# A change to a kernel

A Trainium2 kernel in Tile. Each change is traced through the code before it is run; then its result is given, and at the end why.

## The inputs

From the reference program:

~~~python
D_MODEL = 1024
BATCH = 1
SEQ = 1024
DEPTH = 2
N_MIXERS = 2
N_HEADS = 16
HEAD_DIM = D_MODEL // N_HEADS
CONV_WIDTH = 3
BRANCHES = ((128, 1), (512, 4), (2048, 16))
NUM_BUCKETS = 32
MAX_DISTANCE = 2048
D_FF = ((8 * D_MODEL // 3 + 255) // 256) * 256
EPS = 1e-6
NEG_INF = -1e30
kernel_name = "hybrid_shortconv_dilated_attn_swiglu"
_drawn_inputs = setup_inputs
def setup_inputs(seed: int = 0) -> dict:
    key = jax.random.key(seed)
    ks = jax.random.split(key, 14)
    n_conv = (DEPTH + 1) // 2
    n_attn = DEPTH // 2
    f32 = jnp.float32
    nrm = lambda k, shape, scale: jax.random.normal(k, shape, f32) * scale
    return {
        "x": nrm(ks[0], (BATCH, SEQ, D_MODEL), 1.0),
        "mix_norm": 1.0 + nrm(ks[1], (DEPTH, D_MODEL), 0.05),
        "ffn_norm": 1.0 + nrm(ks[2], (DEPTH, D_MODEL), 0.05),
        "final_norm": 1.0 + nrm(ks[3], (D_MODEL,), 0.05),
        "conv_w_in": nrm(ks[4], (n_conv, D_MODEL, 3 * D_MODEL), D_MODEL ** -0.5),
        "conv_kernel": nrm(ks[5], (n_conv, CONV_WIDTH, D_MODEL), CONV_WIDTH ** -0.5),
        "conv_w_out": nrm(ks[6], (n_conv, D_MODEL, D_MODEL), D_MODEL ** -0.5),
        "attn_w_qkv": nrm(ks[7], (n_attn, D_MODEL, 3 * D_MODEL), D_MODEL ** -0.5),
        "attn_w_out": nrm(ks[8], (n_attn, D_MODEL, D_MODEL), D_MODEL ** -0.5),
        "rel_bias": nrm(ks[9], (NUM_BUCKETS, N_HEADS), 0.2),
        "ffn_w_gate": nrm(ks[10], (DEPTH, D_MODEL, D_FF), D_MODEL ** -0.5),
        "ffn_w_up": nrm(ks[11], (DEPTH, D_MODEL, D_FF), D_MODEL ** -0.5),
        "ffn_w_down": nrm(ks[12], (DEPTH, D_FF, D_MODEL), D_FF ** -0.5),
    }
def setup_inputs(seed=0):
    import zlib
    import numpy as np
    out = dict(_drawn_inputs(seed))
    spreads = {}
    factors = {'rel_bias': 3.245}
    for name, (base, spread) in spreads.items():
        noise = np.random.default_rng([zlib.crc32(name.encode()), seed]).standard_normal(out[name].shape)
        drawn = base * np.exp(spread * noise) if base else spread * noise
        out[name] = __import__('jax').numpy.asarray(drawn.astype(out[name].dtype))
    for name, factor in factors.items():
        out[name] = (out[name] * factor).astype(out[name].dtype)
    return out
~~~

## The kernel

This version passes the check below. Parts that the changes do not touch are left out, as marked.

~~~python
import math
from contextlib import ExitStack
import numpy as np
import concourse.bass as bass
import concourse.tile as tile
from concourse import bass_isa, mybir
from concourse._compat import with_exitstack
F32 = mybir.dt.float32
F32R = mybir.dt.float32r
AF = mybir.ActivationFunctionType
ALU = mybir.AluOpType
PSUM = bass.MemoryType.PSUM
DRAM = bass.MemoryType.DRAM
S = 1024
D = 1024
DF = 2816
H = 16
KT = D // 128
FT = DF // 128
HALF = 512
NPAIR = H // 2
EPS = 1e-6
NEG = -1e30
# ... lines 24 to 29 stand in the diff
L1 = 15 * A1 + 16
L2 = 3 * A2 + 64
G0 = N1
G3 = G0 + N2
NG = G3 + 64
def t5_bucket(dist):
    exact = NBUCKET // 2
    df = np.maximum(dist, 1).astype(np.float32)
    large = exact + (np.log(df / np.float32(exact)) / np.float32(math.log(MAXDIST / exact))
                     * np.float32(NBUCKET - exact)).astype(np.int32)
    return np.where(dist < exact, dist, np.minimum(large, NBUCKET - 1))
def bucket_rows():
    oh = np.zeros((NBUCKET + 1, NG), np.float32)
    def put(col, steps, dilation, ok):
        oh[t5_bucket(np.array(steps * dilation))[()] if ok else NBUCKET, col] = 1.0
    for f in range(N1):
        e, a = f // A1 - 15, f % A1 - 7
        d = 16 * a + e
        put(N1 - 1 - f, d, 1, 0 <= d <= 128)
    for f in range(N2):
        e, a = f // A2 - 3, f % A2 - 31
        d = 4 * a + e
        put(G0 + N2 - 1 - f, d, 4, 0 <= d <= 128)
    for a in range(64):
        put(G3 + 63 - a, a, 16, True)
    return oh
def view(t, off, dims):
    return bass.AP(tensor=t.tensor, offset=t.offset + off, ap=[t.ap[0]] + [list(d) for d in dims])
@with_exitstack
def trunk(ctx: ExitStack, tc: tile.TileContext, x, gains_in, cwi, ck, cwo, wqkv, wo, relb,
          wg, wu, wd, oneh, ident, out):
    nc = tc.nc
    consts = ctx.enter_context(tc.tile_pool(name="consts", bufs=1))
    pages = ctx.enter_context(tc.tile_pool(name="pages", bufs=1))
    psum = ctx.enter_context(tc.tile_pool(name="psum", bufs=8, space=PSUM))
# ... lines 65 to 141 stand in the diff
        for i, k in enumerate(ks):
# ... lines 143 to 159 stand in the diff
    class Norm:
# ... lines 161 to 254 stand in the diff
        nc.vector.memset(rel, NEG)
        nc.gpsimd.dma_start(rel[:NBUCKET], relb)
        t = [page("t0"), page("t1")]
        for c0, c1 in ((0, 512), (512, G0), (G0, G0 + 512), (G0 + 512, NG)):
            w, g = c1 - c0, int(c0 >= G0)
            oh = half_page("oh")
            nc.gpsimd.dma_start(oh[:NBUCKET + 1, :w], oneh[:, c0:c0 + w])
            b = bank()
            nc.tensor.matmul(b[:H, :w], rel, oh[:NBUCKET + 1, :w], start=True, stop=True)
            nc.vector.tensor_copy(t[g][:H, c0 - g * G0:c1 - g * G0], b[:H, :w])
        c0 = N2 - 1 - (3 * A2 + 31 + 63)
        b2, b3 = t[1][:H, c0:c0 + 64], t[1][:H, N2:N2 + 64]
        d, m = half_page("d"), half_page("m")
        d, m = d[:H, :64], m[:H, :64]
        nc.vector.tensor_tensor(out=m, in0=b2, in1=b3, op=ALU.max)
        nc.vector.tensor_tensor(out=d, in0=b2, in1=b3, op=ALU.min)
        nc.vector.tensor_tensor(out=d, in0=d, in1=m, op=ALU.subtract)
        nc.scalar.activation(d, d, AF.Exp)
        nc.scalar.activation(d, d, AF.Ln, bias=1.0)
        nc.vector.tensor_tensor(out=b2, in0=m, in1=d, op=ALU.add)
        nc.gpsimd.dma_start(tables[:, 0:G0], t[0][:H, :G0])
        nc.gpsimd.dma_start(tables[:, G0:G3], t[1][:H, :N2])
    def load_bias(h):
        t = scope["pool"].tile([128, L1 + L2], F32, name="bias", tag="bias", bufs=2)
        base = tables.offset + h * G3
        for r4 in range(4):
            nc.sync.dma_start(t[32 * r4:32 * r4 + 32, 0:L1],
                              bass.AP(tensor=tables.tensor, offset=base + A1 * r4, ap=[[4 * A1, 4], [1, 8], [1, L1]]))
# ... lines 283 to 293 stand in the diff
        in_class = lambda t, off=0: view(t, off, [[32, 4], [128, 4], [1, 32]])
        def class_dst(t, h):
            return view(t, h * HALF, [[128, 4], [32, 4], [1, 32]])
        def to_blocks(dst, src):
            for h in range(2):
                nc.gpsimd.tensor_copy(view(dst, h * HALF, [[128, 4], [8, 16], [1, 8]]),
# ... lines 300 to 312 stand in the diff
                        nc.vector.tensor_tensor(out=class_dst(VT[p], h), in0=in_class(b),
                                                in1=in_class(norm.rstd, h * HALF), op=ALU.mult)
                        if h == 1:
                            VB[p] = page("vb")
                            to_blocks(VB[p], VT[p])
                    elif part == 1:
                        if h == 0:
                            KS[p] = page("ka", F32R), page("kb", F32R)
                        ka, kb = KS[p]
                        t = half_page("kf")
                        nc.vector.tensor_tensor(out=class_dst(t, 0), in0=in_class(b),
                                                in1=in_class(norm.rstd, h * HALF), op=ALU.mult)
                        nc.scalar.activation(ka[0:64, s], t[0:64], AF.Copy)
                        nc.scalar.activation(kb[64:128, s], t[64:128], AF.Copy)
                        nc.vector.tensor_tensor(out=ka[64:128, s], in0=t[0:64], in1=ka[0:64, s], op=ALU.subtract)
                        nc.vector.tensor_tensor(out=kb[0:64, s], in0=t[64:128], in1=kb[64:128, s], op=ALU.subtract)
                        if h == 1:
                            KB[p] = page("kba", F32R), page("kbb", F32R)
                            to_blocks(KB[p][0], ka)
                            to_blocks(KB[p][1], kb)
                    else:
                        if h == 0:
                            QS[p] = page("qa", F32R), page("qb", F32R)
                            QLO[p] = page("ql", F32R)
                        qa, qb = QS[p]
                        t = half_page("qf")
                        nc.vector.scalar_tensor_tensor(t, b, 0.125, norm.rstd[:, s], op0=ALU.mult, op1=ALU.mult)
                        for d in (0, 64):
                            nc.scalar.activation(qa[d:d + 64, s], t[0:64], AF.Copy)
                            nc.scalar.activation(qb[d:d + 64, s], t[64:128], AF.Copy)
                        nc.vector.tensor_tensor(out=QLO[p][0:64, s], in0=t[0:64], in1=qa[0:64, s], op=ALU.subtract)
                        nc.vector.tensor_tensor(out=QLO[p][64:128, s], in0=t[64:128], in1=qb[64:128, s], op=ALU.subtract)
                    yield
        def transposes(p):
            v, vb = VT.pop(p), VB.pop(p)
            for g in range(4):
                b = bank()
                for i in range(4):
                    u = 4 * g + i
                    src = (vb if u < 8 else v)[:, u % 8 * 128:u % 8 * 128 + 128]
                    nc.tensor.transpose(b[:, i * 128:(i + 1) * 128], src, eye)
                for a in range(2):
                    nc.scalar.activation(vx[:, 4 * g:4 * g + 4, 128 * a:128 * a + 64],
                                         view(b, 64 * a, [[128, 4], [1, 64]]), AF.Copy)
                yield
        def scores(p, a, st):
            ks, qs = KS[p][a], QS[p][a]
            part = slice(64 * a, 64 * a + 64)
            kb, q2 = KB[p][a], QLO[p][part]
            bias = st["bias"]
            lf, lh, ld, lp = page("lf"), half_page("lh"), page("ld"), page("lp")
            st.update(lf=lf, lh=lh, ld=ld, lp=lp)
            def mm(o, k, u, qoff, qdims):
                k = k[:, u * 128:u * 128 + 128]
                nc.tensor.matmul(o, k, view(qs, qoff, qdims), start=True, stop=False)
                nc.tensor.matmul(o, k[part], view(q2, qoff, qdims), start=False, stop=True)
            kd = [[128, 4], [1, 32]]
            for c in range(2):
                b = bank()
                for i in range(2):
                    r4 = 2 * c + i
                    mm(b[:, 256 * i:256 * i + 256], ks, r4, r4 * 32, [[512, 2], [128, 4], [1, 32]])
                for ih in range(2):
                    nc.vector.tensor_tensor(out=view(lf, ih * HALF + 64 * c, [[128, 4], [32, 2], [1, 32]]),
                                            in0=view(b, 128 * ih, [[32, 4], [256, 2], [1, 32]]),
                                            in1=view(bias, L1 + L2 - 1 - 32 * ih, [[-A2, 4], [0, 2], [-1, 32]]),
                                            op=ALU.add)
                yield
            b = bank()
            for r4 in range(4):
                mm(b[:, 128 * r4:128 * r4 + 128], ks, 4 + r4, HALF + r4 * 32, kd)
            nc.vector.tensor_tensor(out=view(lh, 0, [[128, 4], [32, 4], [1, 32]]),
                                    in0=view(b, 0, [[32, 4], [128, 4], [1, 32]]),
                                    in1=view(bias, L1 + L2 - 1, [[-A2, 4], [0, 4], [-1, 32]]), op=ALU.add)
            m = page("m")
            st["m"] = m
            nc.vector.tensor_tensor(out=m[:, HALF:], in0=lf[:, HALF:], in1=lh, op=ALU.max)
            yield
            for j in range(0, 8, 2):
                b = bank()
                for i in range(2):
                    jj = j + i
                    if jj < 7:
                        mm(b[:, 256 * i:256 * i + 256], kb, jj,
                           blk(jj), [[blk(jj + 1) - blk(jj), 2], [32, 16], [1, 8]])
                    else:
                        mm(b[:, 256:384], kb, jj, blk(jj), [[32, 16], [1, 8]])
                nc.vector.tensor_tensor(out=view(ld, blk(j), [[32, 16], [8, 2], [1, 8]]),
                                        in0=view(b, 0, [[8, 16], [256, 2], [1, 8]]),
                                        in1=view(bias, L1 - 1, [[-A1, 16], [0, 2], [-1, 8]]), op=ALU.add)
                n = 2 if j < 6 else 1
                step = blk(j + 2) - blk(j + 1) if n == 2 else 8
                nc.vector.tensor_tensor(out=view(lp, blk(j + 1), [[32, 16], [step, n], [1, 8]]),
                                        in0=view(b, 128, [[8, 16], [256, n], [1, 8]]),
                                        in1=view(bias, L1 - 1 - 8, [[-A1, 16], [0, n], [-1, 8]]), op=ALU.add)
                if j == 2:
                    nc.vector.tensor_tensor(out=m[:, :HALF], in0=lf[:, :HALF], in1=ld[:, :HALF], op=ALU.max)
                    q = lambda t: view(t, 8, [[32, 16], [1, 24]])
                    nc.vector.tensor_tensor(out=q(m), in0=q(m), in1=q(lp), op=ALU.max)
                yield
            nc.vector.tensor_tensor(out=m[:, HALF:], in0=m[:, HALF:], in1=ld[:, HALF:], op=ALU.max)
            nc.vector.tensor_tensor(out=m[:, HALF:], in0=m[:, HALF:], in1=lp[:, HALF:], op=ALU.max)
            mb = page("mb")
            st["mb"] = mb
            nc.gpsimd.partition_all_reduce(mb, m, 128, bass_isa.ReduceOp.max)
            yield
        def softmax(st):
            lf, lh, ld, lp, mb = (st[n] for n in ("lf", "lh", "ld", "lp", "mb"))
            for dst, m in ((lf, mb), (lh, mb[:, HALF:]), (ld, mb),
                           (view(lp, 8, [[32, 16], [1, 24]]), view(mb, 8, [[32, 16], [1, 24]])),
                           (lp[:, HALF:], mb[:, HALF:])):
                nc.vector.tensor_tensor(out=dst, in0=dst, in1=m, op=ALU.subtract)
                nc.scalar.activation(dst, dst, AF.Exp)
                yield
        def values(p, a, st):
            lf, lh, ld, lp = (st[n] for n in ("lf", "lh", "ld", "lp"))
            acc = [bank(), bank()]
            kd = [[128, 4], [1, 32]]
            b1 = [[32, 16], [1, 8]]
            def mm(ih, off, dims, u, rhs, first=False, last=False):
                nc.tensor.matmul(view(acc[ih], off, dims), vx[:, u, 64 * a:64 * a + 128], rhs,
                                 start=first, stop=last)
            for ih in range(2):
                for r4 in range(4):
                    mm(ih, r4 * 32, kd, 8 + r4, view(lf, ih * HALF + r4 * 32, kd), first=r4 == 0)
                    if r4 % 2:
                        yield
            for r4 in range(4):
                mm(1, r4 * 32, kd, 12 + r4, view(lh, r4 * 32, kd))
                if r4 % 2:
                    yield
            for j in range(8):
                off = (j % 4) * 8
                mm(j // 4, off, b1, j, view(ld, blk(j), b1), last=False)
                if j:
                    mm(j // 4, off, b1, j - 1, view(lp, blk(j), b1), last=j % 4 == 3)
                yield
            o, z = st["o"], st["z"]
            n0 = slice(64 * a, 64 * a + 64)
            z0 = slice(64 - 64 * a, 128 - 64 * a)
            for ih in range(2):
                s = slice(ih * HALF, (ih + 1) * HALF)
                nc.scalar.activation(z[n0, s], acc[ih][z0], AF.Copy)
# ... lines 456 to 462 stand in the diff
            yield from softmax(st[0])
            yield "gap"
            yield from softmax(st[1])
            yield from values(p, 0, st[0])
            yield from values(p, 1, st[1])
            nc.vector.reciprocal(z, z)
            nc.vector.tensor_tensor(out=o, in0=o, in1=z, op=ALU.mult)
            nc.gpsimd.dma_start(odram[p], o)
        def merge(a, b, na, nb):
            ia = ib = 0
            da = db = False
            while not (da and db):
                if not da and (db or ia * nb <= ib * na):
                    da = next(a, StopIteration) is StopIteration
                    ia += 1
# ... lines 478 to 500 stand in the diff
            X[n] = None
        run(qkv(0, first=True))
        run(transposes(0))
        for p in range(NPAIR):
            if p < NPAIR - 1:
# ... lines 506 to 550 stand in the diff
        return w.reshape(k // 128, 128, n // 128, 128).transpose(2, 1, 0, 3).reshape(n // 128, 128, k)
    def cols(v):
        return v.reshape(-1, KT, 128).transpose(2, 0, 1)
    x = i["x"][0].T.reshape(D, 2, 32, 16).transpose(0, 1, 3, 2).reshape(KT, 128, S)
    gains = np.concatenate([i["mix_norm"], i["ffn_norm"], i["final_norm"][None]], 0)
    return dict(
        x=x, gains=cols(gains),
        conv_w_in=tiles(i["conv_w_in"][0]),
        conv_kernel=i["conv_kernel"][0].reshape(3, KT, 128).transpose(2, 1, 0),
        conv_w_out=tiles(i["conv_w_out"][0]),
        attn_w_qkv=tiles(i["attn_w_qkv"][0]), attn_w_out=tiles(i["attn_w_out"][0]),
        rel_bias=i["rel_bias"],
        ffn_w_gate=np.stack([tiles(w) for w in i["ffn_w_gate"]]),
        ffn_w_up=np.stack([tiles(w) for w in i["ffn_w_up"]]),
        ffn_w_down=np.stack([tiles(w) for w in i["ffn_w_down"]]),
        one_hot=bucket_rows(), identity=np.eye(128, dtype=np.float32),
    )
def kernel(**inputs):
    import concourse.bacc as bacc
    from concourse.bass_utils import run_bass_kernel_spmd
    nc = bacc.Bacc("TRN2", target_bir_lowering=False, num_devices=1)
    arrays, aps = {}, {}
    for name, a in layouts({k: np.asarray(v) for k, v in inputs.items()}).items():
        arrays[f"in_{name}"] = np.ascontiguousarray(a)
        aps[name] = nc.dram_tensor(f"in_{name}", a.shape, mybir.dt.from_np(a.dtype), kind="ExternalInput").ap()
    out = nc.dram_tensor("out_0", (KT, 128, S), F32, kind="ExternalOutput").ap()
    with tile.TileContext(nc) as tc:
        trunk(tc, aps["x"], aps["gains"], aps["conv_w_in"], aps["conv_kernel"],
# ... lines 579 to 582 left out
    return np.ascontiguousarray(got.reshape(D, 2, 16, 32).transpose(1, 3, 2, 0).reshape(1, S, D))
~~~

## The check

Each version is built for the chip and then run in the instruction-level simulator with its race detector on. The run must end, and the outputs must be finite and agree with the reference within bounds. A version can fail by a data race, a semaphore race, a deadlock, NaN or inf, wrong values, a read of memory that it has not written, or a refusal by the build. The simulator fills memory that was never written with NaN and refuses most reads of bytes that still belong to an earlier tile. Tile gives a tile its slot at its first write; tiles of one tag take their slots in the order in which the code first writes them, while other ready work may be reordered; a deadlock over slots is found when the kernel is built.

## Change 1, to the kernel above

~~~diff
--- before.py
+++ after.py
@@ -24,6 +24,7 @@
 NBUCKET = 32
 MAXDIST = 2048
 CHUNKS = (6, 6, 5, 5)
+PAGES = 42
 A1, E1 = 23, 31
 A2, E2 = 95, 7
 N1, N2 = A1 * E1, A2 * E2
@@ -65,77 +66,112 @@
     dram = ctx.enter_context(tc.tile_pool(name="dram", bufs=1, space=DRAM))
     ctx.enter_context(tc.manual_schedule())
     def page(name, dt=F32):
-        return pages.tile([128, 1024], dt, name=name, tag="page", bufs=45)
+        return pages.tile([128, 1024], dt, name=name, tag="page", bufs=PAGES)
     scope = {}
     def half_page(name, dt=F32):
         return scope["pool"].tile([128, 512], dt, name=name, tag="half", bufs=scope["halves"])
     def bank():
         return psum.tile([128, 512], F32, name="bank", tag="bank")
+    def half(h):
+        return slice(h * HALF, (h + 1) * HALF)
     gains = consts.tile([128, 5, KT], F32)
     taps = consts.tile([128, KT, 3], F32)
     ones = consts.tile([128, 128], F32)
     eye = consts.tile([128, 128], F32)
     eps = consts.tile([128, 1], F32)
     zcol = consts.tile([128, 2, 1], F32)
-    slabs = []
-    def slab(key, src):
-        slabs.append((key, src))
+    def split(src, dst=None):
+        w = src.shape[1]
+        if dst is None:
+            if w <= HALF:
+                t = page("w", F32R)
+                dst = t[:, :w], t[:, HALF:HALF + w]
+            else:
+                dst = page("w_hi", F32R)[:, :w], page("w_lo", F32R)[:, :w]
+        hi, lo = dst
+        nc.scalar.activation(hi, src, AF.Copy)
+        nc.vector.tensor_tensor(out=lo, in0=src, in1=hi, op=ALU.subtract)
+        return hi, lo
+    raw_src, raw_tile, raw_state = [], {}, [0]
+    ops, made, op_state = [], {}, [0, 0]
+    def load_raw(upto):
+        while raw_state[0] < min(upto + 1, len(raw_src)):
+            i = raw_state[0]
+            raw_tile[i] = page("raw")
+            nc.sync.dma_start(raw_tile[i][:, :raw_src[i].shape[1]], raw_src[i])
+            raw_state[0] += 1
+    def get_raw(i, ahead=2):
+        load_raw(i + ahead)
+        return raw_tile[i]
+    def ensure(upto):
+        while op_state[0] < min(upto + 1, len(ops)):
+            made[op_state[0]] = ops[op_state[0]][1]()
+            op_state[0] += 1
+    def take(key, ahead=1):
+        i = op_state[1]
+        assert ops[i][0] == key, (ops[i][0], key)
+        ensure(i + ahead)
+        op_state[1] += 1
+        return made.pop(i)
+    def add_slab(key, src):
+        i = len(raw_src)
+        raw_src.append(src)
+        ops.append((key, lambda: split(get_raw(i)[:, :src.shape[1]])))
+    def add_pair(u, src0, src1):
+        i = len(raw_src)
+        raw_src.extend((src0, src1))
+        t = {}
+        def combo(a, b, op):
+            c = half_page("combo")
+            nc.vector.tensor_tensor(out=c, in0=a, in1=b, op=op)
+            return c
+        a11 = lambda: get_raw(i)[:, :HALF]
+        a12 = lambda: get_raw(i)[:, HALF:]
+        a21 = lambda: get_raw(i + 1)[:, :HALF]
+        a22 = lambda: get_raw(i + 1)[:, HALF:]
+        def s2():
+            t["s1"] = combo(a21(), a22(), ALU.add)
+            t["s2"] = combo(t["s1"], a11(), ALU.subtract)
+            return split(t["s2"])
+        make = {
+            1: lambda: split(a11()), 2: lambda: split(a12()), 6: s2, 5: lambda: split(t.pop("s1")),
+            7: lambda: split(combo(a11(), a21(), ALU.subtract)), 4: lambda: split(a22()),
+            3: lambda: split(combo(a12(), t.pop("s2"), ALU.subtract)),
+        }
+        return {m: (("m", u, m), f) for m, f in make.items()}
     for j in range(KT):
         for part in (1, 2, 0):
-            slab(("ci", j, part), cwi[part * KT + j])
+            add_slab(("ci", j, part), cwi[part * KT + j])
         if j % 4 == 3:
             for n in range(KT):
-                slab(("co", j // 4, n), cwo[n][:, (j - 3) * 128:(j + 1) * 128])
+                add_slab(("co", j // 4, n), cwo[n][:, (j - 3) * 128:(j + 1) * 128])
+    def ffn_order():
+        order = [(0, 1), (0, 2), (1, 1), (1, 2)]
+        for u in range(FT):
+            order += [(u, 6), (u, 5), (u, 7)]
+            if 1 <= u < FT - 1:
+                order += [(u + 1, 1), (u + 1, 2)]
+            order += [(u, 4), (u, 3)]
+        return order
     def ffn_slabs(i):
+        units = []
+        for u in range(FT):
+            w = (wg, wu)[u % 2][i]
+            units.append(add_pair((i, u), w[u - u % 2], w[u - u % 2 + 1]))
+        ops.extend(units[u][m] for u, m in ffn_order())
         f0 = 0
         for c, nf in enumerate(CHUNKS):
-            for f in range(f0, f0 + nf):
-                slab(("g", i, f), wg[i, f])
-                slab(("u", i, f), wu[i, f])
             for n in range(KT):
-                slab(("d", i, c, n), wd[i, n][:, f0 * 128:(f0 + nf) * 128])
+                add_slab(("d", i, c, n), wd[i, n][:, f0 * 128:(f0 + nf) * 128])
             f0 += nf
     ffn_slabs(0)
     for p in range(NPAIR):
         for part in (2, 1, 0):
-            slab(("qkv", p, part), wqkv[part * KT + p])
+            add_slab(("qkv", p, part), wqkv[part * KT + p])
     for g in range(2):
         for n in range(KT):
-            slab(("ao", g, n), wo[n][:, g * 512:(g + 1) * 512])
+            add_slab(("ao", g, n), wo[n][:, g * 512:(g + 1) * 512])
     ffn_slabs(1)
-    raws, ready = {}, {}
-    state = {"raw": 0, "prep": 0, "use": 0}
-    AHEAD_RAW, AHEAD = 3, 1
-    def load_raw():
-        i = state["raw"]
-        if i >= len(slabs):
-            return
-        key, src = slabs[i]
-        raws[i] = page("raw")
-        nc.sync.dma_start(raws[i][:, :src.shape[1]], src)
-        state["raw"] += 1
-    def split(raw, w, name):
-        hi, lo = page(name + "_hi", F32R), page(name + "_lo", F32R)
-        nc.scalar.activation(hi[:, :w], raw[:, :w], AF.Copy)
-        nc.vector.tensor_tensor(out=lo[:, :w], in0=raw[:, :w], in1=hi[:, :w], op=ALU.subtract)
-        return hi, lo
-    def prep():
-        i = state["prep"]
-        if i >= len(slabs):
-            return
-        while state["raw"] <= min(i, len(slabs) - 1):
-            load_raw()
-        ready[i] = split(raws.pop(i), slabs[i][1].shape[1], "w")
-        state["prep"] += 1
-    def weights(key):
-        i = state["use"]
-        assert slabs[i][0] == key, (slabs[i][0], key)
-        while state["prep"] <= min(i + AHEAD, len(slabs) - 1):
-            prep()
-        while state["raw"] < min(i + AHEAD_RAW + 1, len(slabs)):
-            load_raw()
-        state["use"] += 1
-        return ready.pop(i)
     def product(w, ks, acts, banks):
         whi, wlo = w
         n = len(ks)
@@ -143,17 +179,24 @@
             ahi, alo = acts[k]
             a = slice(i * 128, (i + 1) * 128)
             first, last = i == 0, i == n - 1
-            for h in banks:
-                s = slice(h * HALF, (h + 1) * HALF)
-                nc.tensor.matmul(banks[h], whi[:, a], ahi[:, s], start=first, stop=False)
-                nc.tensor.matmul(banks[h], whi[:, a], alo[:, s], start=False, stop=False)
-                nc.tensor.matmul(banks[h], wlo[:, a], ahi[:, s], start=False, stop=last)
+            for (c0, c1), b in banks.items():
+                s = slice(c0, c1)
+                b = b[:, :c1 - c0]
+                nc.tensor.matmul(b, whi[:, a], ahi[:, s], start=first, stop=False)
+                nc.tensor.matmul(b, whi[:, a], alo[:, s], start=False, stop=False)
+                nc.tensor.matmul(b, wlo[:, a], ahi[:, s], start=False, stop=last)
             yield
-    def run(gen):
-        for _ in gen:
+    def run(*gens):
+        for _ in zip(*gens):
             pass
+        for g in gens:
+            for _ in g:
+                pass
+    HALVES = ((0, HALF), (HALF, S))
+    def two_banks():
+        return {c: bank() for c in HALVES}
     def both(w, ks, acts):
-        banks = {0: bank(), 1: bank()}
+        banks = two_banks()
         run(product(w, ks, acts, banks))
         return banks
     X = [None] * KT
@@ -161,94 +204,251 @@
         def __init__(self, gi):
             self.g = gi
             self.h = {}
+            self.acc = self.rstd = None
+        def gain(self, k):
+            return gains[:, self.g, k:k + 1]
+        def square(self, k, c0=0, c1=S):
+            s = slice(c0, c1)
+            if self.acc is None:
+                self.acc = page("acc")
+                self.rstd = page("rstd")
+            if k == 0:
+                nc.scalar.activation(self.acc[:, s], X[k][:, s], AF.Square)
+            else:
+                sq = page("sq")
+                nc.scalar.activation(sq[:, s], X[k][:, s], AF.Square)
+                nc.vector.tensor_tensor(out=self.acc[:, s], in0=self.acc[:, s], in1=sq[:, s], op=ALU.add)
         def add(self, k):
-            g = gains[:, self.g, k:k + 1]
             hi, lo = page("h_hi", F32R), page("h_lo", F32R)
-            nc.scalar.activation(hi, X[k], AF.Identity, scale=g)
-            nc.vector.scalar_tensor_tensor(lo, X[k], g, hi, op0=ALU.mult, op1=ALU.subtract)
+            nc.scalar.activation(hi, X[k], AF.Identity, scale=self.gain(k))
+            nc.vector.scalar_tensor_tensor(lo, X[k], self.gain(k), hi, op0=ALU.mult, op1=ALU.subtract)
             self.h[k] = (hi, lo)
             self.square(k)
-        def square(self, k):
-            if k == 0:
-                self.acc = page("acc")
-                nc.scalar.activation(self.acc, X[k], AF.Square)
-            else:
-                sq = page("sq")
-                nc.scalar.activation(sq, X[k], AF.Square)
-                nc.vector.tensor_tensor(out=self.acc, in0=self.acc, in1=sq, op=ALU.add)
-        def stats(self):
-            self.rstd = rstd = page("rstd")
-            for h in range(2):
-                s = slice(h * HALF, (h + 1) * HALF)
-                b = bank()
-                nc.tensor.matmul(b, ones, self.acc[:, s], start=True, stop=True)
-                nc.scalar.activation(rstd[:, s], b, AF.Sqrt, scale=1.0 / D, bias=eps)
-                nc.vector.reciprocal(rstd[:, s], rstd[:, s])
+        def stats(self, c0, c1):
+            w = c1 - c0
+            nt = w // 128
+            b = bank()
+            for t in range(nt):
+                nc.tensor.matmul(b[:, t:t + 1], self.acc[:, c0 + 128 * t:c0 + 128 * t + 128], ones[:, 0:1],
+                                 start=True, stop=True)
+            r = consts.tile([128, 4], F32, name="r", tag="r", bufs=2)
+            nc.scalar.activation(r[:, :nt], b[:, :nt], AF.Sqrt, scale=1.0 / D, bias=eps)
+            nc.vector.reciprocal(r[:, :nt], r[:, :nt])
+            diag = half_page("diag")
+            nc.vector.tensor_tensor(out=view(diag, 0, [[128, nt], [1, 128]]), in0=view(eye, 0, [[0, nt], [1, 128]]),
+                                    in1=view(r, 0, [[1, nt], [0, 128]]), op=ALU.mult)
+            b = bank()
+            nc.tensor.matmul(b[:, :w], ones, diag[:, :w], start=True, stop=True)
+            nc.scalar.activation(self.rstd[:, c0:c1], b[:, :w], AF.Copy)
+        def all_stats(self):
+            for c in HALVES:
+                self.stats(*c)
     def add_to_x(n, banks):
-        for h in banks:
-            s = slice(h * HALF, (h + 1) * HALF)
-            nc.vector.tensor_tensor(out=X[n][:, s], in0=X[n][:, s], in1=banks[h], op=ALU.add)
-    def split_half(hi, lo, s, src):
-        nc.scalar.activation(hi[:, s], src, AF.Copy)
-        nc.vector.tensor_tensor(out=lo[:, s], in0=src, in1=hi[:, s], op=ALU.subtract)
-    def conv(norm, after):
+        for (c0, c1), b in banks.items():
+            nc.vector.tensor_tensor(out=X[n][:, c0:c1], in0=X[n][:, c0:c1], in1=b[:, :c1 - c0], op=ALU.add)
+    def conv(norm, group1):
         z = {}
         for j in range(KT):
             groups = [page("groups") for h in range(2)]
-            pc = both(weights(("ci", j, 1)), range(KT), norm.h)
             if j == 0:
-                norm.stats()
-            pu = both(weights(("ci", j, 2)), range(KT), norm.h)
-            for h in range(2):
-                s = slice(h * HALF, (h + 1) * HALF)
+                pc, pu = two_banks(), two_banks()
+                run(product(take(("ci", j, 1)), range(KT), norm.h, pc),
+                    product(take(("ci", j, 2)), range(KT), norm.h, pu))
+                norm.all_stats()
+            else:
+                pc = both(take(("ci", j, 1)), range(KT), norm.h)
+                pu = both(take(("ci", j, 2)), range(KT), norm.h)
+            for h, k in enumerate(HALVES):
+                s = half(h)
                 c, u = half_page("c"), half_page("u")
-                nc.vector.tensor_tensor(out=c, in0=pc[h], in1=norm.rstd[:, s], op=ALU.mult)
-                nc.vector.tensor_tensor(out=u, in0=pu[h], in1=norm.rstd[:, s], op=ALU.mult)
+                nc.vector.tensor_tensor(out=c, in0=pc[k], in1=norm.rstd[:, s], op=ALU.mult)
+                nc.vector.tensor_tensor(out=u, in0=pu[k], in1=norm.rstd[:, s], op=ALU.mult)
                 nc.vector.tensor_tensor(out=groups[h][:, 64:576], in0=c, in1=u, op=ALU.mult)
                 pad = lambda t, off, n: view(t, off, [[32, 2], [1, n]])
                 nc.gpsimd.tensor_copy(pad(groups[h], 1, 31), pad(groups[h], 512, 31))
                 nc.gpsimd.tensor_copy(pad(groups[h], 0, 1), pad(groups[0], 543, 1) if h else zcol)
-            pb = both(weights(("ci", j, 0)), range(KT), norm.h)
-            zhi, zlo = page("z_hi", F32R), page("z_lo", F32R)
-            z[j] = (zhi, zlo)
-            for h in range(2):
-                s = slice(h * HALF, (h + 1) * HALF)
+            pb = both(take(("ci", j, 0)), range(KT), norm.h)
+            z[j] = page("z_hi", F32R), page("z_lo", F32R)
+            for h, k in enumerate(HALVES):
+                s = half(h)
                 y, b = half_page("y"), half_page("b")
                 tap = lambda w: groups[h][:, 32 * w:32 * w + 512]
                 nc.vector.tensor_scalar(y, tap(0), taps[:, j, 0:1], None, op0=ALU.mult)
                 nc.vector.scalar_tensor_tensor(y, tap(1), taps[:, j, 1:2], y, op0=ALU.mult, op1=ALU.add)
                 nc.vector.scalar_tensor_tensor(y, tap(2), taps[:, j, 2:3], y, op0=ALU.mult, op1=ALU.add)
-                nc.vector.tensor_tensor(out=b, in0=pb[h], in1=norm.rstd[:, s], op=ALU.mult)
+                nc.vector.tensor_tensor(out=b, in0=pb[k], in1=norm.rstd[:, s], op=ALU.mult)
                 nc.vector.tensor_tensor(out=y, in0=y, in1=b, op=ALU.mult)
-                split_half(zhi, zlo, s, y)
-            if j % 4 == 3:
+                split(y, [t[:, s] for t in z[j]])
+            if j == 3:
                 for n in range(KT):
-                    add_to_x(n, both(weights(("co", j // 4, n)), range(j - 3, j + 1), z))
-                    if j == KT - 1:
+                    add_to_x(n, both(take(("co", 0, n)), range(4), z))
+        group1("co", range(4, 8), z)
+    class Swiglu:
+        def __init__(self, i, norm):
+            self.i, self.norm = i, norm
+            self.b = {m: [None] * 4 for m in range(1, 8)}
+            self.f = {}
+        def col(self, m, j, h, k, free=False):
+            x, s = X[4 * j + k], half(h)
+            t = half_page("hcol")
+            nc.vector.scalar_tensor_tensor(t, x[:, s], self.norm.gain(4 * j + k), self.norm.rstd[:, s],
+                                           op0=ALU.mult, op1=ALU.mult)
+            if m:
+                self.b[m][k] = self.split(t)
+            return t
+        def split(self, t):
+            p = page("b", F32R)
+            return split(t, (p[:, :HALF], p[:, HALF:]))
+        def first_half(self):
+            for k in range(4):
+                self.f[k] = self.col(1, 0, 0, k)
+                yield
+            for k in range(4):
+                self.col(2, 1, 0, k)
+                yield
+        def second_half(self):
+            sub = lambda eng, out, a, b: eng.tensor_tensor(out=out, in0=a, in1=b, op=ALU.subtract)
+            rest = {5: [], 7: [], 4: [], 3: []}
+            for k in range(4):
+                b11, b12, b22 = self.f.pop(k), self.col(0, 0, 1, k), self.col(0, 1, 1, k)
+                t2 = half_page("t2")
+                sub(nc.vector, b11, b12, b11)
+                sub(nc.vector, t2, b22, b11)
+                self.b[6][k] = self.split(t2)
+                sub(nc.gpsimd, b12, b22, b12)
+                hi, lo = self.b[2][k]
+                sub(nc.gpsimd, t2, hi, t2)
+                nc.gpsimd.tensor_tensor(out=t2, in0=t2, in1=lo, op=ALU.add)
+                for m, t in ((5, b11), (7, b12), (4, t2), (3, b22)):
+                    rest[m].append(t)
+            for m in (5, 7, 4, 3):
+                for k in range(4):
+                    self.b[m][k] = self.split(rest[m][k])
+        def mm(self, u, m, b, start=False):
+            hi, lo = take(("m", (self.i, u), m), 3)
+            for k in range(4):
+                bhi, blo = self.b[m][k]
+                a = slice(k * 128, k * 128 + 128)
+                nc.tensor.matmul(b, hi[:, a], bhi, start=start and k == 0, stop=False, skip_group_check=True)
+                nc.tensor.matmul(b, hi[:, a], blo, start=False, stop=False, skip_group_check=True)
+                nc.tensor.matmul(b, lo[:, a], bhi, start=False, stop=k == 3, skip_group_check=True)
+        def hidden(self, filled):
+            st, gate = {}, {}
+            def out(u, c, v):
+                if u % 2 == 0:
+                    g = half_page("gate") if v.tensor.name in banks else v
+                    nc.scalar.activation(g, v, AF.Silu)
+                    gate[c] = g
+                    return
+                g = gate.pop(c)
+                nc.vector.tensor_tensor(out=g, in0=v, in1=g, op=ALU.mult)
+                nc.gpsimd.dma_start(hid_dram[self.i][u - 1 + c[0]][:, half(c[1])], g)
+            def save(b):
+                t = half_page("part")
+                nc.scalar.activation(t, b, AF.Copy)
+                return t
+            def add(t, b):
+                nc.vector.tensor_tensor(out=t, in0=t, in1=b, op=ALU.add)
+                return t
+            banks = set()
+            def new_bank():
+                b = bank()
+                banks.add(b.tensor.name)
+                return b
+            for n, (u, m) in enumerate(ffn_order()):
+                d = st.setdefault(u, {})
+                if m == 1:
+                    d["p"] = new_bank()
+                    self.mm(u, 1, d["p"], True)
+                    d["u1"] = save(d["p"])
+                elif m == 2:
+                    q = new_bank()
+                    self.mm(u, 2, q, True)
+                    out(u, (0, 0), add(d.pop("u1"), q))
+                elif m == 6:
+                    self.mm(u, 6, d["p"])
+                    d["u2"] = save(d["p"])
+                elif m == 5:
+                    d["r"] = new_bank()
+                    self.mm(u, 5, d["r"], True)
+                elif m == 7:
+                    self.mm(u, 7, d["p"])
+                    out(u, (1, 1), add(save(d["p"]), d["r"]))
+                elif m == 4:
+                    self.mm(u, 4, d["p"])
+                    out(u, (1, 0), d.pop("p"))
+                else:
+                    self.mm(u, 3, d["r"])
+                    out(u, (0, 1), add(d.pop("u2"), d.pop("r")))
+                filled(n)
+        def load(self, f, hid):
+            t = page("hin")
+            nc.sync.dma_start(t, hid_dram[self.i][f])
+            hid[f] = split(t)
+        def run(self, early, after, final=None):
+            def filled(n):
+                if n == 0:
+                    early()
+                if n == 3:
+                    self.second_half()
+                    X[:] = [None] * KT
+            self.hidden(filled)
+            hid = {}
+            for f in range(CHUNKS[0]):
+                self.load(f, hid)
+            for n in range(KT):
+                if X[n] is None:
+                    X[n] = page("x")
+                    nc.sync.dma_start(X[n], spill[n])
+            f0 = 0
+            for c, nf in enumerate(CHUNKS):
+                last = c == len(CHUNKS) - 1
+                nxt = {}
+                ks = range(f0, f0 + nf)
+                if last and final:
+                    final(("d", self.i, c), ks, hid)
+                    break
+                for n in range(KT):
+                    add_to_x(n, both(take(("d", self.i, c, n)), ks, hid))
+                    if last:
                         after(n)
-    def ffn(i, norm, after):
-        f0 = 0
-        for c, nf in enumerate(CHUNKS):
-            hid = {}
-            for f in range(f0, f0 + nf):
-                pg = both(weights(("g", i, f)), range(KT), norm.h)
-                if f == 0:
-                    norm.stats()
-                pu = both(weights(("u", i, f)), range(KT), norm.h)
-                hid[f] = page("f_hi", F32R), page("f_lo", F32R)
-                for h in range(2):
-                    s = slice(h * HALF, (h + 1) * HALF)
-                    a, u = half_page("a"), half_page("u")
-                    nc.vector.tensor_tensor(out=a, in0=pg[h], in1=norm.rstd[:, s], op=ALU.mult)
-                    nc.scalar.activation(a, a, AF.Silu)
-                    nc.vector.tensor_tensor(out=u, in0=pu[h], in1=norm.rstd[:, s], op=ALU.mult)
-                    nc.vector.tensor_tensor(out=u, in0=a, in1=u, op=ALU.mult)
-                    split_half(*hid[f], s, u)
+                    elif n < CHUNKS[c + 1]:
+                        self.load(f0 + nf + n, nxt)
+                hid = nxt
+                f0 += nf
+    def by_columns(key, ks, acts, pieces, each, between):
+        w = {}
+        for i, piece in enumerate(pieces):
             for n in range(KT):
-                add_to_x(n, both(weights(("d", i, c, n)), range(f0, f0 + nf), hid))
-                if c == len(CHUNKS) - 1:
-                    after(n)
-            f0 += nf
+                if i == 0:
+                    w[n] = take(key + (n,))
+                banks = {piece: bank()}
+                run(product(w[n], ks, acts, banks))
+                add_to_x(n, banks)
+                each(n, piece)
+                between(i, n)
+    spill = [dram.tile([128, 1024], F32, name=f"spill{n}") for n in range(KT)]
+    hid_dram = [[dram.tile([128, 1024], F32, name=f"hid{i}_{f}") for f in range(FT)] for i in range(2)]
+    def into_ffn(i, norm):
+        sw = Swiglu(i, norm)
+        def group1(key, ks, acts):
+            pre = []
+            def between(j, n):
+                if j == 1 and n == 1:
+                    norm.stats(0, HALF)
+                    pre.append(sw.first_half())
+                if pre:
+                    next(pre[0], None)
+                    next(pre[0], None) if n > 4 else None
+                if j == 1:
+                    nc.gpsimd.dma_start(spill[n], X[n])
+                    if n == 5:
+                        ensure(op_state[1] + 2)
+            by_columns((key, 1), ks, acts, HALVES, lambda n, c: norm.square(n, *c), between)
+            run(pre[0])
+        def early():
+            norm.stats(HALF, S)
+        return sw, group1, early
     tables = dram.tile([H, G3], F32, name="tables")
     def bias_tables():
         rel = consts.tile([NBUCKET + 1, H], F32, name="rel")
@@ -283,11 +483,10 @@
         nc.sync.dma_start(t[:, L1:L1 + L2], bass.AP(tensor=tables.tensor, offset=base + G0,
                                                     ap=[[A2, 4], [1, 32], [1, L2]]))
         return t
-    spill = [dram.tile([128, 1024], F32, name=f"spill{n}") for n in range(KT)]
     odram = [dram.tile([128, 1024], F32, name=f"odram{n}") for n in range(NPAIR)]
     def blk(j):
         return (j // 4) * HALF + (j % 4) * 8
-    def attention(norm, after):
+    def attention(norm):
         KS, KB, QS, QLO, VT, VB = {}, {}, {}, {}, {}, {}
         vx = scope["pool"].tile([128, 16, 192], F32, name="vx", tag="vx", bufs=1)
         nc.vector.memset(vx[:, :, 64:128], 1.0)
@@ -300,13 +499,13 @@
                                       view(src, h * HALF, [[8, 4], [32, 16], [1, 8]]))
         def qkv(p, first=False):
             for part in (2, 1, 0):
-                w = weights(("qkv", p, part))
+                w = take(("qkv", p, part))
                 for h in range(2):
-                    s = slice(h * HALF, (h + 1) * HALF)
+                    s = half(h)
                     b = bank()
-                    yield from product(w, range(KT), norm.h, {h: b})
+                    yield from product(w, range(KT), norm.h, {HALVES[h]: b})
                     if first and part == 2 and h == 0:
-                        norm.stats()
+                        norm.all_stats()
                     if part == 2:
                         if h == 0:
                             VT[p] = page("vt")
@@ -456,7 +655,7 @@
                 nc.scalar.activation(o[n0, s], acc[ih][n0], AF.Copy)
             yield
         def heads(p):
-            o, z = page("o"), page("z")
+            o, z = (scope["pool"].tile([128, 1024], F32, name=n, tag=n, bufs=1) for n in "oz")
             st = [dict(bias=load_bias(2 * p + a), o=o, z=z) for a in range(2)]
             yield from scores(p, 0, st[0])
             yield from scores(p, 1, st[1])
@@ -478,23 +677,23 @@
                 else:
                     db = next(b, StopIteration) is StopIteration
                     ib += 1
-        def out_product(g, ps, wait):
+        def attended(ps):
             acts = {}
             for p in ps:
                 t = page("oin")
                 nc.sync.dma_start(t, odram[p])
-                acts[p] = split(t, 1024, "o")
+                acts[p] = split(t)
+            return acts
+        def out_product(g, ps):
+            acts = attended(ps)
             for n in range(KT):
-                w = weights(("ao", g, n))
-                if X[n] is None:
-                    X[n] = page("x")
-                    nc.sync.dma_start(X[n], spill[n])
-                for h in range(2):
+                w = take(("ao", g, n))
+                X[n] = page("x")
+                nc.sync.dma_start(X[n], spill[n])
+                for c in HALVES:
                     b = bank()
-                    yield from product(w, ps, acts, {h: b})
-                    add_to_x(n, {h: b})
-                if g == 1:
-                    after(n)
+                    yield from product(w, ps, acts, {c: b})
+                    add_to_x(n, {c: b})
         bias_tables()
         for n in range(KT):
             nc.gpsimd.dma_start(spill[n], X[n])
@@ -506,45 +705,56 @@
                 merge(qkv(p + 1), heads(p), 54, 50)
                 run(transposes(p + 1))
             else:
-                merge(out_product(0, range(0, 4), True), heads(p), 64, 50)
-        run(out_product(1, range(4, 8), False))
+                merge(out_product(0, range(0, 4)), heads(p), 64, 50)
+        return attended
+    nc.scalar.dma_start(gains, gains_in)
+    load_raw(0)
     for n in range(KT):
         X[n] = page("x")
-    nc.sync.dma_start(X[0], x[0])
-    load_raw()
-    nc.gpsimd.dma_start(gains, gains_in)
-    for n in range(1, KT):
         nc.sync.dma_start(X[n], x[n])
-    load_raw()
+        if n == 1:
+            load_raw(1)
+    load_raw(2)
     nc.gpsimd.dma_start(taps, ck)
     nc.gpsimd.dma_start(eye, ident)
     nc.vector.memset(ones, 1.0)
     nc.vector.memset(eps, EPS)
     nc.vector.memset(zcol, 0.0)
-    norm = Norm(0)
-    for n in range(KT):
-        norm.add(n)
-    nxt = Norm(2)
     with tc.tile_pool(name="first", bufs=1) as scope["pool"]:
-        scope["halves"] = 8
-        conv(norm, nxt.add)
-        norm, nxt = nxt, Norm(1)
-        ffn(0, norm, nxt.add)
-    norm, nxt = nxt, Norm(3)
+        scope["halves"] = 18
+        norm = Norm(0)
+        ensure(0)
+        for n in range(KT):
+            norm.add(n)
+            if n == 1:
+                ensure(1)
+        sw, group1, early = into_ffn(0, Norm(2))
+        conv(norm, group1)
+        norm = Norm(1)
+        sw.run(early, norm.add)
     with tc.tile_pool(name="second", bufs=1) as scope["pool"]:
         scope["halves"] = 4
-        attention(norm, nxt.add)
-    norm, nxt = nxt, Norm(4)
+        attended = attention(norm)
     with tc.tile_pool(name="third", bufs=1) as scope["pool"]:
-        scope["halves"] = 8
-        ffn(1, norm, nxt.square)
-    nxt.stats()
-    for n in range(KT):
-        for h in range(2):
-            s = slice(h * HALF, (h + 1) * HALF)
-            nc.vector.scalar_tensor_tensor(X[n][:, s], X[n][:, s], gains[:, 4, n:n + 1], nxt.rstd[:, s],
-                                           op0=ALU.mult, op1=ALU.mult)
-        nc.sync.dma_start(out[n], X[n])
+        scope["halves"] = 18
+        sw, group1, early = into_ffn(1, Norm(3))
+        group1("ao", range(4, 8), attended(range(4, 8)))
+        norm = Norm(4)
+        def final(key, ks, hid):
+            pieces = ((0, HALF), (HALF, 768), (768, S))
+            def finish(i):
+                norm.stats(*pieces[i])
+                s = slice(*pieces[i])
+                for n in range(KT):
+                    nc.vector.scalar_tensor_tensor(X[n][:, s], X[n][:, s], norm.gain(n), norm.rstd[:, s],
+                                                   op0=ALU.mult, op1=ALU.mult)
+                    nc.sync.dma_start(out[n][:, s], X[n][:, s])
+            def between(i, n):
+                if i and n == 1:
+                    finish(i - 1)
+            by_columns(key, ks, hid, pieces, lambda n, c: norm.square(n, *c), between)
+            finish(len(pieces) - 1)
+        sw.run(early, None, final)
 def layouts(i):
     def tiles(w):
         k, n = w.shape
~~~

### Trace

1. Hunks in order.
- `PAGES = 42` replaces 45 slots of tag "page".
- `split`, `load_raw`, `ensure`, `take`, `add_pair`: weight preparation; narrow splits share one page; `combo` uses tag "half".
- `product`, `run`, `two_banks`: banks keyed by column range.
- `Norm.stats`: one-column matmuls, `diag`, broadcast matmul.
- `conv`, `Swiglu`, `by_columns`, `into_ffn`: Strassen-Winograd FFN, `hid_dram`, `spill`.
- `attention`: `o`, `z` become tags of pool "second"; `attended` is returned.
- Main: "half" gets 18 slots in "first" and "third"; `final` in three pieces.

2. SBUF bytes per partition. Old worst scope, "second": 45×4096 = 184320, halves 8192, `vx` 16×192×4 = 12288, `bias` with L1+L2 = 361+349 = 710 floats, 2840 B padded to 2848, ×2 = 5696. Sum 210496. New "second": 172032+8192+12288+5696+8192 (`o`, `z`) = 206400, smaller. New "first": 172032+18×2048 = 208896, plus consts of about 1.5 KiB (160+96+512+512+32+32+64+64 = 1472), giving 210368. That is below the old 210496 plus consts, and below the roughly 212992 usable that the Trainium skill, "SBUF — State Buffer", states. Space fits.

3. Is the algebra right? With out = A·B, A11 = `w[u-u%2][:, :HALF]` (k 0..3), A21 from the second slab. S1 = A21+A22, S2 = S1−A11, m7 = A11−A21, m3 = A12−S2. B11 = `col(1,0,0,k)`, B21 = `col(2,1,0,k)`, B12 = `col(0,0,1,k)`, B22 = `col(0,1,1,k)`. `b11` becomes T1 = B12−B11, `t2` = B22−T1 = T2, `b12` = B22−B12 = T3, then `t2` = hi−T2+lo = B21−T2 = −T4.
- C11 = P1+P2: `add(d.pop("u1"), q)`, (0,0).
- p = P1+P6 = U2 saved as `u2`; after m7 p = U3; C22 = U3+P5, (1,1).
- m4 adds A22·(−T4): C21 = U3−P4, (1,0).
- r = P5+P3, plus U2: C12, (0,1).
All four match. Unit u=0 is gate for f 0,1, u=1 is up for f 0,1; store index `u - 1 + c[0]` = 0,1. For u=21: 20,21. `gate.pop(c)` follows the gate's `out` for each c, since (0,7) precedes (1,7), and so on.

4. Key order. `ffn_slabs` puts all "m" ops, then all "d" ops; `hidden` walks the same `ffn_order()`, then `run` takes ("d", i, c, n). `by_columns((key, 1), ...)` yields ("co",1,n) and ("ao",1,n); `final` yields ("d",1,3,n). With `ahead=3`, s2 (m6) is made before m5 pops "s1" and before m3 pops "s2". The asserts hold.

5. PSUM accumulation. Bank p: start on m1 only, read by `save`, then m6, m7, m4 accumulate. The Trainium skill, "PSUM — Partial Sum Buffer", allows a synchronised read mid-group and says bits stay set until the next first matmul; p is one live tile, so no other group clears it. Live banks in steady state: p(u), r(u), p(u+1), q: 4 of 8. In `stats`, each `b[:, t:t + 1]` is its own start/stop group; clearing bits leaves data, and `r[:, :nt]` reads only written columns. `diag[:, :w]` is written for nt×128 = w, also for w = 256.

6. `v.tensor.name in banks`: only (1,0) passes a bank. If an SBUF tile matched, a fresh half tile results, harmless. Names "bank" and "part" differ.

7. First writes before reads. `rstd[:, 0:512]` is written at j=1, n=1 before `first_half` reads it; `acc[:, 0:512]` is complete after piece 0. `early()` at n=0 writes the second half before `second_half` at n=3. `self.b[6]` is first needed at n=4. `first_half` gets next calls at n=1..4 (4) and 5..7 (6), over the 8 needed. `spill[n]` is written after `add_to_x` of piece 1 and reloaded in `run`. `hid_dram[f]` gets both halves. In `square`, `sq[:, s]` is written and read on the same slice. In `softmax`/`values`, `o` and `z` rows are written per head as before. `out_product(0)` reloads X; `group1("ao", ...)` uses those pages. No unwritten read.

8. Operands. Gpsimd `sub(nc.gpsimd, t2, hi, t2)` is SBUF only, with an F32R input. DMAs of `g` are F32 to F32 from SBUF. `add(save(d["p"]), d["r"])` has one PSUM input. `out=g, in0=v, in1=g` has at most one. The fp32 one-column matmul uses `ones` as F32; the Trainium skill does not say that this is refused. `run(*gens)`: zip drops one yield of the first generator only at its end; all k are still emitted.

9. Page slots, 42. In `by_columns` for "co": X 8, z[4..7] 8, w[n] width 512 one page each 8, `acc`, `rstd` 2, `b[1]`, `b[2]` 8, `sq` 1: 35. At n==5 `ensure(op_state[1] + 2)` makes m-splits for (0,1),(0,2),(1,1): 3 pages. Raws: `a11` at i loads i..i+2; (1,1) at i+2 loads to i+4: 5 raws, all with later readers. By n=5 of piece 1, w[0..5] are released (−6): 35−6+8 = 37. At the `take` of n=7 piece 0, op (0,1) and raws i..i+2 exist: X 8, z 8, w 8, 2, sq 1, 1, 3 = 31; `b` then grows as w shrinks. Under 42.

10. At `second_half` (n=3): X 8, `rstd` 1, `b` up to 28, made ops ahead (0,6),(0,5),(0,7): 3. `take` at n=3 has i=3, ensuring op 6. Raws: (0,7) done releases raw i? a11, a12: m3 of unit 0 still needs `a12` of raw i, m4 needs raw i+1; unit 1 needs i+2, i+3; raw i+4 is allocated by (1,1). The X tiles: X[k], X[4+k] have their last reader in `col` of trip k, and spill stores are done. During the k loop: X 8→0, b 8→12. After: b 28, ops 3, raws 5, `rstd` released: 36. Fits.

11. Steady `hidden`: b 28, ops up to 4 (current plus 3 ahead), raws. At taking (u,6), ahead reaches (u+1,1), whose `get_raw(i+2)` loads to i+4; (u+1,2) the same. Live raws i..i+4: 5. At (u,4): ahead (u,3),(u+1,6),(u+1,5); `a21` of u+1 is i+3, loading i+5, while raw i is freed once (u,3) is made, earlier in order. Total 28+4+6 = 38 at most.

12. Down phase: hid 12 pages, nxt up to 12, X 8, weights width 768 two pages ×2 = 4, raws 3, hin 1: 40. In the last chunk of FFN 0 `norm.add` grows: hid 10, X 8, h 16, acc, rstd 2, sq 1, weights 4, raws 3: 44 at the end? `rstd` takes its slot at first write (−1). At n=7, h pages are written after the product, so weight n=7 and hid are freed: before that h is 14: 10+8+14+1+4+raws. Raws unsplit: 2. Sum 39, plus sq 40. Fits. `final`: hid 10, X 8, w 16, acc, rstd, sq 3: 37.

13. Half slots, 18, in `second_half`: `rest` holds 16 tiles. Others live: `u1` popped for both units; `gate[(0,0)]` consumed at n=3; "s2" of unit 0 lives until m3, "s1" freed after m5 split: 17. `diag` is freed. Fits by one. Pool "second" has 4 halves for `diag`, `oh`, `d`, `m`, `kf`, `qf` and `lh`; `diag` is used briefly. Attention pages drop by 3 while `o`, `z` leave; a margin that cannot be fully summed here.

14. Weighing. No certain fault appears. Riskiest: the 17 of 18 half slots, closed by `X`-independent splits `self.split(rest[m][k])` that need only pages; and attention's page count. Forecast is a pass.

Verdict before the run: it passes the check (chance of passing: 62 in 100).

### Result

The version passed the check.

## Why change 1 passed

A near version deadlocked:

~~~text
DeadlockException: Deadlock detected!
Tile t2_2660 (needed by I-2662, InstTensorTensor from kernel.py::311) is waiting for a slot of tag 'half' of pool 'first' (bufs=17); all of that tag's slots are held by combo_2562, hcol_2369, hcol_2392, hcol_2415, hcol_2438, hcol_2461, hcol_2466, hcol_2499, hcol_2504, hcol_2620, hcol_2622, hcol_2632, hcol_2634, hcol_2644, hcol_2646, hcol_2656, hcol_2658.
If the tiles on a line above must be live at the same time, raise bufs= for their tag or give some of them another tag.
  line 784, in kernel: with tile.TileContext(nc) as tc:
~~~

From that version to this one (the hunks that bear on the fault; 4 others are left out):

~~~diff
--- before.py
+++ after.py
@@ -294,7 +294,7 @@
             nc.vector.scalar_tensor_tensor(t, x[:, s], self.norm.gain(4 * j + k), self.norm.rstd[:, s],
                                            op0=ALU.mult, op1=ALU.mult)
-            self.f[j, h, k] = t
             if m:
                 self.b[m][k] = self.split(t)
+            return t
         def split(self, t):
             p = page("b", F32R)
@@ -302,5 +302,5 @@
         def first_half(self):
             for k in range(4):
-                self.col(1, 0, 0, k)
+                self.f[k] = self.col(1, 0, 0, k)
                 yield
             for k in range(4):
@@ -308,10 +308,8 @@
                 yield
         def second_half(self):
-            f = self.f
             sub = lambda eng, out, a, b: eng.tensor_tensor(out=out, in0=a, in1=b, op=ALU.subtract)
+            rest = {5: [], 7: [], 4: [], 3: []}
             for k in range(4):
-                self.col(0, 0, 1, k)
-                self.col(0, 1, 1, k)
-                b11, b12, b21, b22 = f[0, 0, k], f[0, 1, k], f[1, 0, k], f[1, 1, k]
+                b11, b12, b22 = self.f.pop(k), self.col(0, 0, 1, k), self.col(0, 1, 1, k)
                 t2 = half_page("t2")
                 sub(nc.vector, b11, b12, b11)
@@ -319,8 +317,12 @@
                 self.b[6][k] = self.split(t2)
                 sub(nc.gpsimd, b12, b22, b12)
-                sub(nc.gpsimd, b21, b21, t2)
-            for m, key in ((5, (0, 0)), (7, (0, 1)), (4, (1, 0)), (3, (1, 1))):
+                hi, lo = self.b[2][k]
+                sub(nc.gpsimd, t2, hi, t2)
+                nc.gpsimd.tensor_tensor(out=t2, in0=t2, in1=lo, op=ALU.add)
+                for m, t in ((5, b11), (7, b12), (4, t2), (3, b22)):
+                    rest[m].append(t)
+            for m in (5, 7, 4, 3):
                 for k in range(4):
-                    self.b[m][k] = self.split(f.pop(key + (k,)))
+                    self.b[m][k] = self.split(rest[m][k])
         def mm(self, u, m, b, start=False):
             hi, lo = take(("m", (self.i, u), m), 3)
@@ -720,5 +722,5 @@
     nc.vector.memset(zcol, 0.0)
     with tc.tile_pool(name="first", bufs=1) as scope["pool"]:
-        scope["halves"] = 17
+        scope["halves"] = 18
         norm = Norm(0)
         ensure(0)
~~~

The place where the near version failed is tag "half" in `second_half`. The four tiles per trip that go into `rest` keep their slots until the closing loop `self.split(rest[m][k])`, which is written after the whole k loop.

In the near version `col` stored every tile with `self.f[j, h, k] = t`, so the b21 tiles of `first_half` stayed live for `sub(nc.gpsimd, b21, b21, t2)`. That makes 4×4 = 16 `hcol` tiles. The message lists 16 `hcol` holders plus `combo_2562`, likely "s2" of unit 0, which m3 reads later. All 17 slots were held, and `t2_2660`, likely the last trip's, needed an 18th. Its slot could come only from reads written after it. Tile found this while building, so no program resulted.

Here `col(2, 1, 0, k)` drops its tile after its split. B21 is rebuilt from `hi, lo = self.b[2][k]`, and the result is written into `t2` itself. The peak is 4 each of `b11`, `b12`, `b22`, `t2`, plus one `combo`: 17, against `scope["halves"] = 18`.

The rule comes from the message: tiles of one tag that must be live together need that many slots. Either edit alone balances the count (18 of 18, or 17 of 17); neither was run alone.

On a chip. No chip run of this version is shown, and a pass in the simulator leaves that open.

The trace in hindsight. Step 13 decided it: 16 tiles in `rest` plus "s2" give 17 of 18, the same count as the 17 holders in the near version's message.

Step 9 has two slips, and neither raises a count. At n==5 `ensure(op_state[1] + 2)` makes only (0,2) and (1,1), since the `take` of n=7 in piece 0 already made (0,1). Its sum of 31 counts `rstd`, which is first written in piece 1, so that sum is 30.

The pass settles the F32R Pool input, the one-column matmul and attention's page margin for the build and simulator only.

To carry over. When a change collects tiles in a list or dict for a later loop, count every tile of that tag that is live at the last trip, including tiles held by look-ahead work, against the tag's `bufs`.
